# A change to a kernel

A Trainium2 kernel in Tile. Each change is traced through the code before it is run; then its result is given, and at the end why.

## The inputs

From the reference program:

~~~python
D_MODEL = 2048
BATCH = 1
SEQ = 256
DEPTH = 1
CTX_LEN = 256
GRID_W = 64
HEAD_DIM = D_MODEL // 16
N_HEADS_A = 8
N_KV_A = 2
GQA_GROUP = N_HEADS_A // N_KV_A
WINDOW = 128
BLOCK = 128
N_HEADS_B = 8
NB_ROWS = 8
NB_COLS = 16
D_FF = ((8 * D_MODEL // 3 + 255) // 256) * 256
CONV_W = 3
ROPE_BASE = 10000.0
EPS = 1e-6
NEG_INF = -1e30
W_QA = N_HEADS_A * HEAD_DIM
W_KA = N_KV_A * HEAD_DIM
W_B = N_HEADS_B * HEAD_DIM
SPLIT_WIDTHS = (W_QA, W_KA, W_KA, W_B, W_B, W_B, D_MODEL, D_MODEL)
SPLIT_POINTS = tuple(sum(SPLIT_WIDTHS[:i + 1]) for i in range(len(SPLIT_WIDTHS) - 1))
D_IN = sum(SPLIT_WIDTHS)
kernel_name = 'hybrid_dit_window_gqa_natten_convffn'
_drawn_inputs = setup_inputs
def setup_inputs(seed: int = 0) -> dict:
    key = jax.random.key(seed)
    ks = jax.random.split(key, 20)
    def nrm(k, shape, scale):
        return jax.random.normal(k, shape, jnp.float32) * scale
    def gain(k):
        return 1.0 + nrm(k, (DEPTH, D_MODEL), 0.05)
    return {
        'x': nrm(ks[0], (BATCH, SEQ, D_MODEL), 1.0),
        'c': nrm(ks[1], (BATCH, D_MODEL), 1.0),
        'ctx': nrm(ks[2], (BATCH, CTX_LEN, D_MODEL), 1.0),
        'c_ctx': nrm(ks[3], (D_MODEL,), 1.0),
        'w_mod': nrm(ks[4], (DEPTH, D_MODEL, 6 * D_MODEL), D_MODEL ** -0.5),
        'b_mod': nrm(ks[5], (DEPTH, 6 * D_MODEL), 0.01),
        'g_attn_pre': gain(ks[6]),
        'g_attn_post': gain(ks[7]),
        'g_ffn_pre': gain(ks[8]),
        'g_ffn_post': gain(ks[9]),
        'w_in': nrm(ks[10], (DEPTH, D_MODEL, D_IN), D_MODEL ** -0.5),
        'sink_a': nrm(ks[11], (DEPTH, N_HEADS_A), 1.0),
        'rpb_b': nrm(ks[12], (DEPTH, N_HEADS_B, 2 * NB_ROWS - 1, 2 * NB_COLS - 1), 0.5),
        'w_br_a': nrm(ks[13], (DEPTH, W_QA, D_MODEL), W_QA ** -0.5),
        'w_br_b': nrm(ks[14], (DEPTH, W_B, D_MODEL), W_B ** -0.5),
        'w_o': nrm(ks[15], (DEPTH, D_MODEL, D_MODEL), D_MODEL ** -0.5),
        'w_up': nrm(ks[16], (DEPTH, D_MODEL, 2 * D_FF), D_MODEL ** -0.5),
        'conv_w': nrm(ks[17], (DEPTH, CONV_W, 2 * D_FF), CONV_W ** -0.5),
        'conv_b': nrm(ks[18], (DEPTH, 2 * D_FF), 0.01),
        'w_down': nrm(ks[19], (DEPTH, D_FF, D_MODEL), D_FF ** -0.5),
    }
def setup_inputs(seed=0):
    import zlib
    import numpy as np
    out = dict(_drawn_inputs(seed))
    spreads = {}
    factors = {'b_mod': 2.933, 'sink_a': 8.0, 'conv_b': 8.0}
    for name, (base, spread) in spreads.items():
        noise = np.random.default_rng([zlib.crc32(name.encode()), seed]).standard_normal(out[name].shape)
        drawn = base * np.exp(spread * noise) if base else spread * noise
        out[name] = jnp.asarray(drawn.astype(out[name].dtype))
    for name, factor in factors.items():
        out[name] = (out[name] * factor).astype(out[name].dtype)
    return out
~~~

## The kernel

This version passes the check below. Parts that the changes do not touch are left out, as marked.

~~~python
from contextlib import ExitStack
import numpy as np
import concourse.bass as bass
import concourse.tile as tile
from concourse import mybir
from concourse._compat import with_exitstack
from concourse.masks import make_identity
F32 = mybir.dt.float32
F32R = mybir.dt.float32r
AF = mybir.ActivationFunctionType
ALU = mybir.AluOpType
P = 128
D = 2048
KT = D // P
S = 256
L = 256
T2 = S + L
HD = 128
NHA, NKVA, NHB = 8, 2, 8
GRP = NHA // NKVA
DFF = 5632
FT = DFF // P
NMOD = 96
EPS = 1e-6
NEG = -1e30
SCALE = HD ** -0.5
C_BMOD = 0
# ... lines 28 to 31 left out
C_CW = 160
C_CB = C_CW + 3 * 2 * FT
C_SINK = C_CB + 2 * FT
NCOL = C_SINK + NHA
B_V = 0
B_Q = 10
B_BR = B_Q + 16
B_WO = B_BR + 48
B_UP = B_WO + 16
B_DN = B_UP + 88
NBLK = B_DN + 44
NK1 = 6
NK2 = NKVA + NHB - NK1
ND = 4
SW = (KT - ND) * P // 4
KW = (NKVA + NHB) * P
@with_exitstack
def layer_kernel(ctx, tc, xc, xt, ccol, crow, wm_sc, wm_sd, wm_sh, wm_b, cols, wk, wkt, ws, rope, mask_a, bias_b, out):
    nc = tc.nc
    sync = nc.sync
    cp = ctx.enter_context(tc.tile_pool(name="cp", bufs=1))
    wp = ctx.enter_context(tc.tile_pool(name="wp", bufs=2))
    up = ctx.enter_context(tc.tile_pool(name="up", bufs=2))
    ps = ctx.enter_context(tc.tile_pool(name="ps", bufs=1, space=bass.MemoryType.PSUM))
    def acc(name):
        return ps.tile([P, 512], F32, tag="a", bufs=6, name=name)
    def bank(name):
        return ps.tile([P, 512], F32, tag="b", bufs=2, name=name)
    col = cp.tile([P, NCOL], F32, name="col")
    cc = cp.tile([P, KT, 32], F32, name="cc")
    ident = cp.tile([P, P], F32, name="ident")
    modx = cp.tile([P, 64], F32, name="modx")
    gcol = cp.tile([P, 2, KT], F32, name="gcol")
    bgc = cp.tile([P, KT], F32, name="bgc")
    eps = cp.tile([P, 1], F32, name="eps")
# ... lines 67 to 69 left out
    sel = cp.tile([P, 2], F32, name="sel")
    sel_ = nc.vector.tensor_reduce(
        out=sel[:], in_=ident[:].rearrange("p (j w) -> p w j", j=4)[:, 0:2, :], axis=mybir.AxisListType.X, op=ALU.add)
    c2 = col[:, C_CW : C_CW + 2 * KT].rearrange("p (k v) -> p k v", v=2)
    def warm_table(fn, nm, src):
        t = up.tile([P, 1], F32, tag="warm", bufs=1, name=f"warm_{nm}")
        return nc.scalar.activation(t[:], src, fn).ins
    cp.tile([P, 80], F32, name="rim")
# ... lines 78 to 80 left out
    x1d = tc.dram_tile([P, 2, D], F32, name="x1d")
    sild = tc.dram_tile([2 * KT, P], F32, name="sild")
    ggd = tc.dram_tile([2, KT, P], F32, name="ggd")
    shd = tc.dram_tile([2, D], F32, name="shd")
    nraw = [0]
    nmod = [0]
    def raw_block(src, shape=(P, 2048), parts=1):
        nraw[0] += 1
        r = wp.tile([P, 2048], F32, tag="raw", bufs=4, name=f"raw{nraw[0]}")
        n = int(np.prod(shape[1:]))
        v = r[:, :n]
        for q in range(0, n, n // parts):
            w = slice(q, q + n // parts) if parts > 1 else slice(None)
            sync.dma_start(out=v[:, w] if len(shape) == 2 else v.rearrange("p (a b) -> p a b", a=shape[1]), in_=src[:, w] if parts > 1 else src)
        return v
    def split(hi, lo, src, after=None):
        with ExitStack() as es:
            if after:
                es.enter_context(tc.issue_after(after[0]))
            a_ = nc.scalar.activation(hi, src, AF.Copy)
        with ExitStack() as es:
            if after:
                es.enter_context(tc.issue_after(after[1]))
            v_ = nc.vector.tensor_tensor(out=lo, in0=src, in1=hi, op=ALU.subtract)
        return a_.ins, v_.ins
    def halves(r, off, pool=None, after=None):
        n = r.shape[-1]
        b = 1 if pool else 2
        h, lo = (
            (pool or wp).tile([P, 2048 + 128], F32R, tag=f"w{q}", bufs=b, name=f"w{q}{nraw[0]}")[:, off : off + 2048]
            for q in "hl")
        for q in (slice(0, n // 2), slice(n // 2, n)):
            last[:] = split(h[:, q], lo[:, q], r[:, q], after)
        return h, lo
    srcs = [(wk[k, :, : NK1 * P], (P, NK1 * P)) for k in range(2)]
    srcs += [(wk[2 * g : 2 * g + 2, :, : NK1 * P].rearrange("k p n -> p k n"), (P, 2, NK1 * P)) for g in range(1, 8)]
    b0 = len(srcs)
    srcs += [(ws[i], (P, 2048)) for i in range(NBLK)]
    raws, parts, nblk, place, queue, last = {}, {q: None for q in range(b0)}, [b0], {}, {}, []
    def load_to(i):
        for q in range(min(i, len(srcs) - 1) + 1):
            if q not in raws:
                raws[q] = raw_block(*srcs[q])
    def split_to(i):
        load_to(i)
        for q in range(min(i, len(srcs) - 1) + 1):
            if q not in parts:
                parts[q] = halves(raws[q], 8 if q - b0 < B_Q else 0, place.get(q), queue.get(q))
    def block(ahead=2, split=True):
        i = nblk[0]
        nblk[0] += 1
        split_to(i + 1 if split else i)
        load_to(i + ahead)
        return parts[i]
    def mm2(pt, wh, wl, act, k0, n, kk0, first, last, step=P, off=0):
        for i in range(n):
            a = act[:, kk0 + i]
            w = slice((k0 + i) * step + off, (k0 + i) * step + off + P)
            nc.tensor.matmul(pt[:, :], wh[:, w], a, start=first and i == 0, stop=False, skip_group_check=True)
            nc.tensor.matmul(pt[:, :S], wl[:, w], a[:, 0], start=False, stop=last and i == n - 1, skip_group_check=True)
    def add_halves(out_, pt, nm):
        t = up.tile([P, S], F32, tag="half", bufs=2, name=f"half_{nm}")
        a_ = nc.scalar.activation(t[:], pt[:, S:], AF.Copy)
        v_ = nc.vector.tensor_tensor(out=out_, in0=pt[:, :S], in1=t[:], op=ALU.add)
        return a_.ins, v_.ins
    def rstd_of(pt, dst):
        nc.scalar.activation(dst, pt, AF.Sqrt, scale=1.0 / D, bias=eps[:, 0:1])
        return nc.vector.reciprocal(dst, dst).ins
    held, mod_end = [], [48]
    def load_mod():
        if nmod[0] + len(held) < mod_end[0]:
            held.append(raw_block(wm_b[nmod[0] + len(held)]))
    def mods(n, row, ahead=1):
        for _ in range(min(n, mod_end[0] - nmod[0])):
            if not held:
                load_mod()
            r = held.pop(0)
            j = nmod[0]
            nmod[0] += 1
            if ahead:
                load_mod()
            nc.vector.scalar_tensor_tensor(
                out=r, in0=r, scalar=1.0, in1=row, op0=ALU.mult, op1=ALU.mult, accum_out=modx[:, j : j + 1])
    def silu_row(pool, tag="crb", bufs=1, v=0, like=F32):
        r = pool.tile([P, D + (0 if like == F32 else 128)], like, tag=tag, bufs=bufs, name=f"crb{v}_{nmod[0]}")
        r = r if like == F32 else r[:, :D].bitcast(F32)
        sync.dma_start(out=r, in_=sild[v * KT : v * KT + KT].rearrange("a b -> (a b)").partition_broadcast(P))
        return r
    def gain_cols(i, j0, g0, pool):
        g = pool.tile([P, 120], F32, tag="gr", bufs=1, name=f"gr{i}")[:, :KT]
        nc.vector.tensor_tensor(
            out=g, in0=modx[:, j0 : j0 + KT], in1=col[:, C_BMOD + 32 + j0 : C_BMOD + 32 + j0 + KT], op=ALU.add)
        nc.vector.tensor_tensor(out=g, in0=g, in1=col[:, g0 : g0 + KT], op=ALU.mult)
        return g
    def gain_dram(i, g):
        pt = bank(f"ptg{i}")
        nc.tensor.transpose(pt[:KT, :P], g, ident[:])
        e = up.tile([P, P], F32, tag="half", bufs=2, name=f"ge{i}")
        nc.scalar.activation(e[:KT, :], pt[:KT, :P], AF.Copy)
        sync.dma_start(out=ggd[i], in_=e[:KT, :])
    def gain_row(i, dst):
        sync.dma_start(out=dst, in_=ggd[i].rearrange("a b -> (a b)").partition_broadcast(P))
    def keep_busy(n, nm, pt=None):
        pt = bank(f"busy_{nm}") if pt is None else pt
        for _ in range(n):
            p_ = nc.tensor.matmul(pt[:, :P], ident[:], ident[:], start=True, stop=True)
        return p_.ins
    zs = ExitStack()
    with ExitStack() as mx:
        hp = mx.enter_context(tc.tile_pool(name="hp", bufs=1))
        hh = hp.tile([P, 2, KT, 2, S], F32R, name="h")
        hx, hc = hh[:, 0], hh[:, 1]
        room = hc.rearrange("p k a s -> p (k a s)")
        ap = mx.enter_context(tc.tile_pool(name="ap", bufs=1))
        kT = ap.tile([P, NKVA + NHB, T2], F32, name="kT")
        with ExitStack() as at:
            ones = kT[:, 0, :P]
            nc.gpsimd.memset(ones, 1.0)
            def rope_of(t, which, nm):
                tr = up.tile([P, S], F32, tag="half", bufs=2, name=f"tr_{nm}")
                for a, b in ((0, 64), (64, 0)):
                    nc.scalar.activation(tr[a : a + 64, :], t[b : b + 64, :], AF.Copy)
                nc.vector.tensor_tensor(out=t, in0=t, in1=rp[which][:, 0], op=ALU.mult)
                nc.vector.tensor_tensor(out=tr[:], in0=tr[:], in1=rp[which][:, 1], op=ALU.mult)
                nc.vector.tensor_tensor(out=t, in0=t, in1=tr[:], op=ALU.add)
            kv = at.enter_context(ExitStack())
            st = kv.enter_context(ExitStack())
            hcp = st.enter_context(tc.tile_pool(name="hcp", bufs=1))
            shc = hcp.tile([P, 2, KT], F32, name="shc")
            sp = st.enter_context(tc.tile_pool(name="sp", bufs=1, side="right"))
            xn = sp.tile([P, KT, T2], F32, name="xn")
            ssq = sp.tile([P, T2], F32, tag="ssq", bufs=1, name="ssq")
            Gc = sp.tile([P, KT, 2], F32, name="Gc")
            sh0 = sp.tile([P, ND, 2], F32, name="sh0")
            rsc = {}
            def load_sc(k):
                if k < KT:
                    rsc[k] = raw_block(wm_sc[k], parts=1 if k else 2)
            def load_xn(k, n=2):
                if k < KT:
                    sync.dma_start(out=xn[:, k : k + n], in_=xc[:, k : k + n])
# ... lines 222 to 236 left out
            def narrow(k, n):
                pm = bank(f"pm{k}")
                for t in range(n):
                    for q in range(KT):
                        j = q % 4
                        nc.tensor.matmul(
                            pm[32 * j : 32 * j + 32, t * P : t * P + P], cc[:, q, :], rsc[k + t][:, q * P : q * P + P],
                            start=q < 4, stop=q >= KT - 4, skip_group_check=True)
                return pm
            def evacuated(k, n, pm):
                ev = up.tile([P, 2 * P], F32, tag="half", bufs=2, name=f"ev{k}")
                with ExitStack() as es:
                    if k == KT - 2:
                        es.enter_context(tc.issue_after(done_u[k][0]))
                    e_ = nc.scalar.activation(ev[:, : n * P], pm[:, : n * P], AF.Copy)
                if k < 5:
                    queue[k] = (e_.ins, e_.ins)
                return ev
            def scale_of(k, n, ev):
# ... lines 256 to 279 left out
                return a_.ins, v_.ins
            def first_low(after):
                for v in range(2):
                    with tc.issue_after(after):
                        v_ = nc.vector.scalar_tensor_tensor(
                            out=hh[:, v, 0, 1], in0=xn[:, 0, v * S : v * S + S], scalar=Gc[:, 0, v : v + 1], in1=hh[:, v, 0, 0],
                            op0=ALU.mult, op1=ALU.subtract)
                queue[0, 4 * P] = (done[0], v_.ins)
            sq_ = []
            def squares(k, after, behind=None):
                sq = sp.tile([P, 2, T2], F32, tag="sq", bufs=2, name=f"sq{k}")
                with tc.issue_after(after):
                    sq_[:] = [nc.scalar.activation(sq[:], xn[:, k : k + 2], AF.Square).ins]
                if k:
                    with ExitStack() as es:
                        if behind:
                            es.enter_context(tc.issue_after(behind))
                        nc.vector.tensor_tensor(out=sq[:, 0], in0=sq[:, 0], in1=sq[:, 1], op=ALU.add)
                    return nc.vector.tensor_tensor(out=ssq[:], in0=ssq[:], in1=sq[:, 0], op=ALU.add).ins
                return nc.vector.tensor_tensor(out=ssq[:], in0=sq[:, 0], in1=sq[:, 1], op=ALU.add).ins
            ru = {}
            def load_unit(u):
                if u < KT + KT // 2:
                    ru[u] = sp.tile([P, 2, T2], F32, tag="sq", bufs=2, name=f"ru{u}").rearrange("p a b -> p (a b)")
                    k = 2 * (u - KT)
                    sync.dma_start(
                        out=ru[u].rearrange("p (a b) -> p a b", a=2),
                        in_=wk[k : k + 2, :, NK1 * P :].rearrange("k p n -> p k n"))
            done_u = {}
            def unit(u):
# ... lines 310 to 314 left out
                h = wp.tile([P, 2048 + 128], F32R, tag="wh", bufs=2, name=f"ku{u}")[:, 8:]
# ... lines 316 to 324 left out
            def load_sd(t):
                if t < ND:
                    rsd[t] = sp.tile([P, D], F32, tag="sd", bufs=1, name=f"sd{t}")
                    sync.dma_start(out=rsd[t], in_=wm_sd[t])
            def dot(after=None):
                t, v = divmod(ndot[0], 2)
                ndot[0] += 1
# ... lines 332 to 341 left out
                return d_
            def keys(pk, wh, wl, o, k, part=slice(0, 3)):
                w = slice(o, o + P)
                for a, wt in ((0, wh), (0, wl), (1, wh))[part]:
                    nc.tensor.matmul(
                        pk[:], wt[:, w], hh[:, :, k, a], start=k == 0 and a == 0 and wt is wh,
                        stop=k == KT - 1 and a == 1)
# ... lines 349 to 355 left out
            for k in range(KT):
# ... lines 357 to 365 left out
                if k == 2:
                    cr = sp.tile([P, D], F32, tag="sd", bufs=1, name="cr")[: 2 * KT, :P]
# ... lines 368 to 389 left out
                for i in range(NK1):
# ... lines 391 to 414 left out
                    if k == KT - 3 and i == 3:
                        pss = bank("pss")
                        nc.tensor.matmul(pss[:], ones, ssq[:], start=True, stop=True)
                        rs = sp.tile([P, T2], F32, tag="ssq", bufs=1, name="rs")
# ... lines 419 to 422 left out
            def whole(k):
                for v in range(2):
                    h_, x_, s_ = hh[:, v, k], xn[:, k, v * S : v * S + S], shc[:, v, k : k + 1]
                    nc.scalar.activation(h_[:, 0], x_, AF.Identity, bias=s_)
                    nc.vector.scalar_tensor_tensor(
                        out=h_[:, 1], in0=x_, scalar=s_, in1=h_[:, 0], op0=ALU.add, op1=ALU.subtract)
# ... lines 429 to 431 left out
            for k in range(KT):
# ... lines 433 to 458 left out
                for i in range(k % 4 == 1, NK2):
                    keys(pk[i], *units[KT + k // 2], (k % 2) * NK2 * P + i * P, k)
                    if k == KT - 2 and i < 2:
# ... lines 462 to 464 left out
                        ev = up.tile([P, 2 * P], F32, tag="half", bufs=2, name=f"evsh{i}")
# ... lines 466 to 476 left out
                    if k == KT - 1 and i == 2:
                        pt = bank("ptsd")
                        nc.tensor.transpose(pt[: 2 * KT, :P], shc[:].rearrange("p a b -> p (a b)"), ident[:])
                        ev = up.tile([P, 2 * P], F32, tag="half", bufs=2, name="evsd")
# ... lines 481 to 489 left out
            vp = at.enter_context(tc.tile_pool(name="vp", bufs=1, side="right"))
            vv = vp.tile([P, 4, 1280], F32, name="vv")
            rowp = mx.enter_context(tc.tile_pool(name="rowp", bufs=1))
            cbp = kv.enter_context(tc.tile_pool(name="cbp", bufs=1))
            rp = [(vp, cbp)[i].tile([P, 2, S], F32, name=f"rp{i}") for i in range(2)]
# ... lines 495 to 497 left out
            for v in range(2):
                shr.append((cbp, rowp)[v].tile([P, D], F32, tag="row", name=f"shr{v}"))
                sync.dma_start(out=shr[v], in_=shd[v].partition_broadcast(P))
            junk = cbp.tile([P, D], F32, name="junk")
            kb = cbp.tile([P, NKVA + NHB, 2], F32, name="kb")
# ... lines 503 to 505 left out
            def key_bias(i):
                for v in range(2):
                    o_ = slice(v * S, v * S + S)
                    nc.scalar.activation(kT[:, i, o_], kT[:, i, o_], AF.Identity, bias=kb[:, i, v : v + 1])
                if i >= NHB:
                    rope_of(kT[:, i, :S], 1, f"k{i}")
# ... lines 512 to 551 left out
            bzp = at.enter_context(tc.tile_pool(name="bzp", bufs=1, side="right"))
            bz = bzp.tile([P, 5, S], F32, name="bz")
            sync.dma_start(out=bz[:, 0:2], in_=bias_b[0])
            nc.gpsimd.memset(bz[:, 4], 0.0)
            gq = mx.enter_context(tc.tile_pool(name="gq", bufs=3))
            sgs = {}
            order = [*range(NHA, NHA + NHB), *range(NHA)]
            def ob(hd):
                p = order.index(hd)
                return kT[:, p % NHB, p // NHB * S : p // NHB * S + S]
            at2 = at.enter_context(tc.tile_pool(name="at2", bufs=2, side="right"))
            def gate_done(j, i):
                def f(pg):
                    g = gq.tile([P, S], F32, tag=f"g{i}", name=f"g{j}_{i}")
                    add_halves(g[:], pg, f"g{j}_{i}")
                    sgs[j, i] = g
                return f
            qs, ra = {}, {}
            def q_split(hd, t):
                o = 4 * T2 + order.index(hd) % 3 * T2
                qs[hd] = room[:, o : o + T2].rearrange("p (a s) -> p a s", a=2)
                split(qs[hd][:, 0], qs[hd][:, 1], t)
            def q_rope(hd):
                if hd < NHA:
                    t = ra.pop(hd)
                    rope_of(t[:], 0, f"q{hd}")
                    q_split(hd, t[:])
            def q_done(hd):
                def f(pq):
                    qt_ = at2.tile([P, S], F32, tag="rq", bufs=1, name=f"rq{hd}")
                    if hd < NHA:
                        ra[hd] = qt_
                        add_halves(qt_[:], pq, f"q{hd}")
                    else:
                        t = up.tile([P, S], F32, tag="half", name=f"qb{hd}")
                        nc.scalar.activation(t[:], pq[:, S:], AF.Copy, scale=SCALE)
                        nc.vector.scalar_tensor_tensor(
                            out=qt_[:], in0=pq[:, :S], scalar=SCALE, in1=t[:], op0=ALU.mult, op1=ALU.add)
                        q_split(hd, qt_[:])
# ... lines 591 to 593 left out
            def fill(half):
                if half == 0:
                    n = len(todo)
                    if not n:
                        return
                    cur[:] = [block(2), acc(f"pq{n}"), todo.pop(0)]
                if cur:
                    (wh, wl), pq, done = cur
                    mm2(pq, wh, wl, hx, 8 * half, 8, 8 * half, half == 0, half == 1)
                    if half == 1:
                        done(pq)
                        cur.clear()
            pTs, sms, ks, vs = {}, {}, {}, {}
            def keys_of(hd):
                i = NHB + hd // GRP if hd < NHA else hd - NHA
                if i not in ks:
                    o = [(len(ks) % 2 * 2 + q) * T2 for q in range(2)]
                    ks[i] = [room[:, q : q + T2] for q in o]
                    split(*ks[i], kT[:, i], last)
                return ks[i]
            def vals_of(hd):
                i = hd // GRP if hd < NHA else 2 + hd - NHA
                if i not in vs:
                    o = [(12 + len(vs) % 2 * 2 + q) * T2 - 8 for q in range(2)]
                    vs[i] = [room[:, q : q + T2].rearrange("p (b d) -> p b d", b=4) for q in o]
                    split(*vs[i], vv[:, :, i * P : i * P + P], last)
                return vs[i]
            def scores(hd):
# ... lines 622 to 627 left out
                st_ = at2.tile([P, 2, 4], F32, tag="st", bufs=3, name=f"st{hd}")
                for qt in range(2):
# ... lines 630 to 633 left out
                    sm = sms[hd, qt] = at2.tile([P, T2], F32, tag="sm", bufs=4, name=f"sm{hd}_{qt}")
# ... lines 635 to 646 left out
            def transposes(hd):
                pT = pTs[hd] = room[:, 7 * T2 : 11 * T2].rearrange("p (b a s) -> p b a s", b=4, a=2)
                for qt in range(2):
                    pt = bank(f"pt{hd}_{qt}")
                    for b in range(4):
                        nc.tensor.transpose(pt[:, b * P : b * P + P], sms[hd, qt][:, b * P : b * P + P], ident[:])
                    cs = slice(qt * P, qt * P + P)
                    split(pT[:, :, 0, cs], pT[:, :, 1, cs], pt[:].rearrange("p (b q) -> p b q", b=4))
            def values(hd):
                vh, vl = vals_of(hd)
                po = acc(f"po{hd}")
                for b in range(4):
                    for q, (v_, a) in enumerate(((vh, 0), (vh, 1), (vl, 0))):
                        nc.tensor.matmul(
                            po[:, :S], v_[:, b], pTs[hd][:, b, a], start=b == 0 and q == 0, stop=b == 3 and q == 2)
                nc.scalar.activation(ob(hd), po[:, :S], AF.Copy)
            NH = NHA + NHB
# ... lines 664 to 689 left out
        zp = zs.enter_context(tc.tile_pool(name="zp", bufs=1, side="right"))
        zz = zp.tile([P, KT, 2, S], F32R, name="zz")
        br = zs.enter_context(ExitStack())
        gp = br.enter_context(tc.tile_pool(name="gp", bufs=2, side="right"))
        crb = crb[0]
        oab = hc
        def gate(j, i):
            wh, wl = block()
            pg = acc(f"pg{j}_{i}")
            mm2(pg, wh, wl, hx, 0, KT, 0, True, True)
            mods(1, crb[:])
            gate_done(j, i)(pg)
            nc.scalar.activation(sgs[j, i][:], sgs[j, i][:], AF.Sigmoid)
        for j in range(KT):
# ... lines 704 to 720 left out
            for i in range(2):
                pb = acc(f"pb{j}_{i}")
                mm2(pb, wh, wl, oab, i * 8, 8, i * 8, True, True)
                t = gp.tile([P, S], F32, tag="bt", name=f"bt{j}_{i}")
# ... lines 725 to 729 left out
    final = []
    def norm_gain(act, nk, yg, grow, ss, nm, lead, done, extra=None):
        for c in range(4):
            py = [acc(f"py_{nm}{c}_{t}") for t in range(2)]
            cs = slice(c * 512, c * 512 + 512)
            def part(wts, g, t):
                wh, wl = wts
                for kk in range(4):
                    k = 4 * g + kk
                    w = slice(kk * 512, kk * 512 + 512)
                    for q, (a, wt) in enumerate(((0, wh), (1, wh), (0, wl))):
                        p_ = nc.tensor.matmul(
                            py[t][:], act[:, k, a, t * P : t * P + P], wt[:, w],
                            start=k == 0 and q == 0, stop=k == nk - 1 and q == 2)
                final[:] = [p_.ins]
            def close(t, after=None):
                with ExitStack() as es:
                    if after:
                        es.enter_context(tc.issue_after(after))
                    nc.scalar.activation(yg[:, t, cs], py[t][:], AF.Square, accum_out=ss[:, t, c : c + 1])
                nc.vector.tensor_tensor(out=yg[:, t, cs], in0=py[t][:], in1=grow[:, cs], op=ALU.mult)
            n = nk // 4
            for g in range(n if c < 3 else n - lead):
                wts = block(3)
                for t in range(2):
                    part(wts, g, t)
                if extra:
                    extra(c, g)
            if c < 3:
                for t in range(2):
                    close(t)
                if c == 1:
                    warm_table(AF.Sqrt, nm, ss[:, 0, 0:1])
            else:
                wts, after = [], None
                for g in range(n - lead, n):
                    wts.append(block(3))
                    part(wts[-1], g, 0)
                for t in range(2):
                    if t:
                        for i, g in enumerate(range(n - lead, n)):
                            part(wts[i], g, 1)
                    close(t, after)
                    after = done(t)
        return after
    def rstd_tok(ss, r):
        nc.vector.tensor_reduce(out=r, in_=ss[:, :3], axis=mybir.AxisListType.X, op=ALU.add)
        nc.vector.tensor_scalar(out=r, in0=r, scalar1=1.0 / D, scalar2=EPS, op0=ALU.mult, op1=ALU.add)
        a_ = nc.scalar.activation(r, ss[:, 3:4], AF.Sqrt, scale=1.0 / D, bias=r)
        v_ = nc.vector.reciprocal(r, r)
        return a_.ins, v_.ins
    hs = ctx.enter_context(ExitStack())
    h2p = hs.enter_context(tc.tile_pool(name="h2p", bufs=1))
    h2 = h2p.tile([P, KT, 2, S], F32R, name="h2")
    with ExitStack() as ys:
        yp = ys.enter_context(tc.tile_pool(name="yp", bufs=1))
        x1 = yp.tile([P, 2, D], F32, name="x1")
        def beside(c, g):
            if g == 2 and c in (1, 2):
                sync.dma_start(out=x1[:, c - 1], in_=xt[:, c - 1])
            if c < 3 and g:
                mods(1, crb[:], (c, g) != (2, 3))
            if (c, g) == (2, 3):
                nc.vector.tensor_tensor(
                    out=modx[:, 16:48], in0=modx[:, 16:48], in1=col[:, C_BMOD + 48 : C_BMOD + 80], op=ALU.add)
                nc.vector.scalar_tensor_tensor(
                    out=gcol[:, 1, :], in0=modx[:, 32:48], scalar=1.0, in1=col[:, C_GPRE2 : C_GPRE2 + KT],
                    op0=ALU.add, op1=ALU.mult)
        yg = yp.tile([P, 2, D], F32, name="yg")
        grow = yp.tile([P, D], F32, name="grow")
        ss = yp.tile([P, 2, 2, 4], F32, name="ss")
        r = yp.tile([P, 2, 52], F32, name="r")
        crb = silu_row(yp)
# ... lines 803 to 805 left out
        def diagonal(n, t):
            dg[n] = yp.tile([P, P], F32, name=f"dg{n}")
            return nc.scalar.activation(dg[n][:], ident[:], AF.Copy, scale=r[:, n, t : t + 1]).ins
        def scaled(t, c0, c1, act=False):
            cs, r_ = slice(c0 * P, c1 * P), r[:, 1, t : t + 1]
            if act:
                return nc.scalar.activation(yg[:, t, cs], x1[:, t, cs], AF.Copy, scale=r_).ins
            return nc.vector.tensor_scalar(out=yg[:, t, cs], in0=x1[:, t, cs], scalar1=r_, scalar2=None, op0=ALU.mult).ins
# ... lines 814 to 851 left out
        ptx, behind = {}, []
        def turn(b, ts, js=None):
            if b not in ptx:
                ptx[b] = (acc if b % 2 else bank)(f"ptx{b}")
            for t in ts:
                for f, j in enumerate(group[b]):
                    if js and j not in js:
                        continue
                    d = ptx[b][:, f * S + t * P : f * S + t * P + P]
                    if t == 0 and b < 4:
                        nc.tensor.matmul(d, x1[:, t, j * P : j * P + P], dg[1][:], start=True, stop=True)
                    else:
                        nc.tensor.transpose(d, yg[:, t, j * P : j * P + P], ident[:])
        def split_h2(b):
            with ExitStack() as es:
                for i_ in behind:
                    es.enter_context(tc.issue_after(i_))
                behind[:] = split_tiles(b)
            return behind
        def split_tiles(b):
            for f, j in enumerate(group[b]):
                g_, s_ = gcol[:, 1, j : j + 1], modx[:, 16 + j : 17 + j]
                px = ptx[b][:, f * S : f * S + S]
                t_ = up.tile([P, S], F32, tag="half", bufs=2, name=f"h2t{j}")
# ... lines 876 to 884 left out
            return a_.ins, v_.ins
        def first_pairs(k, part=0):
            for i in range(4):
                w = slice(k % 4 * 512 + i * P, k % 4 * 512 + i * P + P)
                if part == 0:
                    mm2(pu[i], wh, wl, h2, k % 4, 1, k, False, k == KT - 1, step=512, off=i * P)
                elif part == 1:
                    for q, wt in enumerate((wh, wl)):
                        nc.tensor.matmul(pu[i][:, :S], wt[:, w], h2[:, k, 0], start=q == 0, stop=False, skip_group_check=True)
                else:
                    nc.tensor.matmul(pu[i][:, S:], wh[:, w], h2[:, k, 1], start=False, stop=False, skip_group_check=True)
        wh, wl = parts[nblk[0]]
        with tc.issue_after(p_), tc.manual_schedule(engines={mybir.EngineType.PE}):
# ... lines 898 to 914 left out
            first_pairs(0, 2)
            queue[nblk[0] + 1] = split_h2(2)[:]
            block(3)
            behind[:] = last
            turn(3, (1,))
            first_pairs(1)
            split_h2(3)
            with tc.issue_after(behind[0]):
                behind[0] = scaled(0, 12, 16, True)
            with tc.issue_after(behind[1]):
                behind[1] = scaled(1, 12, 16)
            for k in range(2, KT):
                if k % 4 == 0:
                    wh, wl = parts[nblk[0]]
                b = {5: 4, 7: 5, 8: 6, 10: 7, 12: 8}.get(k)
                if b:
                    turn(b, (0, 1))
                    split_h2(b)
                    if b % 2 == 0:
                        queue[nblk[0] + 1] = behind[:]
                        block(3)
                first_pairs(k)
            for q in range(2):
                sync.dma_start(out=x1d[:, q], in_=x1[:, q])
    fp = ctx.enter_context(tc.tile_pool(name="fp", bufs=1, side="right"))
    cv = hs.enter_context(tc.tile_pool(name="cv", bufs=2))
    crb = silu_row(cv)
    mod_end[0] = 64
    ff = fp.tile([P, FT, 2, S], F32R, name="ff")
    def evac(pu, f):
        u = cv.tile([P, S], F32, tag="u", name=f"u{f}")
        return u, add_halves(u[:], pu, f"u{f}")
    def conv(u, f, i):
        a = cv.tile([P, S], F32, tag=f"a{i}", name=f"a{f}")
        cw = [col[:, C_CW + 3 * f + q : C_CW + 3 * f + q + 1] for q in range(3)]
        nc.scalar.activation(a[:], u[:], AF.Identity, scale=cw[1], bias=col[:, C_CB + f : C_CB + f + 1])
        nc.vector.scalar_tensor_tensor(
            out=a[:, 1:], in0=u[:, : S - 1], scalar=cw[0], in1=a[:, 1:], op0=ALU.mult, op1=ALU.add)
        nc.vector.scalar_tensor_tensor(
            out=a[:, : S - 1], in0=u[:, 1:], scalar=cw[2], in1=a[:, : S - 1], op0=ALU.mult, op1=ALU.add)
        return a
    def gate(j, a, g):
        nc.scalar.activation(g[:], g[:], AF.Silu)
        nc.vector.tensor_tensor(out=a[:], in0=a[:], in1=g[:], op=ALU.mult)
        split(ff[:, j, 0], ff[:, j, 1], a[:])
    def early(j):
        gate(j, *(conv(evac(pu[2 * j + i], j + i * FT)[0], j + i * FT, i) for i in range(2)))
    late, p, aa = [lambda: early(0), lambda: late.append(lambda: early(1))], None, {}
    for j in range(2, FT + 1):
        for i in range(2):
            now, late = late, []
            if p is not None:
                j_, i_ = (j, 0) if i else (j - 1, 1)
                f = j_ + i_ * FT
                u, queue[nblk[0] + 1] = evac(p, f)
                def rest(u=u, f=f, j=j_, i=i_):
                    aa[j, i] = conv(u, f, i)
                    if i:
                        late.append(lambda: gate(j, aa.pop((j, 0)), aa.pop((j, 1))))
                now.append(rest)
            if j < FT:
                wh, wl = block(3)
            with tc.issue_after(last[0]), tc.issue_after(last[1]):
                for fn in now:
                    fn()
                mods(i if j % 2 == 0 and j > 3 else 0, crb[:])
                if (j, i) == (40, 0):
                    gr = gain_cols(1, 48, C_GPOST2, cv)
            if j == 43 and i == 0:
                gain_dram(1, gr)
            if j < FT:
                p = acc(f"pu{j}_{i}")
                mm2(p, wh, wl, h2, 0, KT, 0, True, True)
            else:
                p = None
    hs.close()
    yp = ctx.enter_context(tc.tile_pool(name="yp2", bufs=1))
    x1 = yp.tile([P, 2, D], F32, name="x1b")
    sync.dma_start(out=x1, in_=x1d)
    yg = yp.tile([P, 2, D], F32, name="yg2")
    grow = yp.tile([P, D], F32, name="grow2")
    ss = yp.tile([P, 2, 4], F32, name="ss_2")
    r = yp.tile([P, 2], F32, name="r_2")
    gain_row(1, grow)
    def finish(t):
        rstd_tok(ss[:, t], r[:, t : t + 1])
        for c in range(4):
            cs = slice(c * 512, c * 512 + 512)
            nc.vector.scalar_tensor_tensor(
                out=x1[:, t, cs], in0=yg[:, t, cs], scalar=r[:, t : t + 1], in1=x1[:, t, cs],
                op0=ALU.mult, op1=ALU.add)
            (sync if c % 2 else nc.scalar).dma_start(out=out[:, t, cs], in_=x1[:, t, cs])
    norm_gain(ff, FT, yg, grow, ss, "d", 2, finish)
def _constants():
    half = HD // 2
    n = half // 2
    inv = (np.float32(10000.0) ** (-np.arange(n, dtype=np.float32) / np.float32(n))).astype(np.float32)
    t = np.arange(S)
    cos, sin = np.empty((HD, S), np.float32), np.empty((HD, S), np.float32)
    for a, pos in ((0, t // 64), (half, t % 64)):
        ang = inv[:, None] * pos.astype(np.float32)[None, :]
        for b, sgn in ((0, -1.0), (n, 1.0)):
            cos[a + b : a + b + n] = np.cos(ang)
            sin[a + b : a + b + n] = sgn * np.sin(ang)
    sc = np.float32(SCALE)
    perm = np.concatenate([np.arange(n) + o for o in (0, half, n, half + n)])
    rope = np.ascontiguousarray(np.stack([cos * sc, sin * sc, cos, sin], axis=1)[perm]).astype(np.float32)
    q, k = np.arange(S)[:, None], np.arange(S)[None, :]
    m = np.where(np.abs(k - q) <= 128, 0.0, NEG).astype(np.float32)
    mask = np.ascontiguousarray(m.reshape(2, P, S).transpose(1, 0, 2))
    qr, qc, kr, kc = q // 64, q % 64, k // 64, k % 64
    dr = kr - qr + 7
    dc = np.clip(kc - qc, -15, 15) + 15
    st = np.clip(qc - 8, 0, 48)
    ok = (kc >= st) & (kc < st + 16)
    return rope, perm, mask, dr, dc, ok
_INS = ["xc", "xt", "ccol", "crow", "wm_sc", "wm_sd", "wm_sh", "wm_b", "cols", "wk", "wkt", "ws", "rope", "mask_a", "bias_b"]
def _layout(x, c, ctx, c_ctx, w_mod, b_mod, g_attn_pre, g_attn_post, g_ffn_pre, g_ffn_post,
            w_in, sink_a, rpb_b, w_br_a, w_br_b, w_o, w_up, conv_w, conv_b, w_down):
    f = lambda a: np.asarray(a)
    x, ctx, w_mod, w_in = f(x)[0], f(ctx)[0], f(w_mod)[0], f(w_in)[0]
    rope, perm, mask, dr, dc, ok = _constants()
    def feat(a):
        return a.T.reshape(KT, P, -1).transpose(1, 0, 2)
    def cols_of(v):
        return v.reshape(-1, P).T
    def units(w):
        k, n = w.shape
        return w.reshape(k // P, P, n // P, P).transpose(2, 1, 0, 3)
# ... lines 1044 to 1057 left out
        axis=1)
    ws = np.empty((NBLK, P, 2048), w_in.dtype)
    qa, ka, va, qb, kb, vb, ga, gb = np.split(w_in, np.cumsum([1024, 256, 256, 1024, 1024, 1024, 2048])[:7], axis=1)
    qa, ka = (a.reshape(D, -1, HD)[:, :, perm].reshape(D, -1) for a in (qa, ka))
    flat = lambda a: a.reshape(-1, P, 2048)
    o["wk"] = np.concatenate([kb, ka], axis=1).reshape(KT, P, KW)
    o["wkt"] = np.concatenate([kb, ka], axis=1).T.reshape(NKVA + NHB, P, D)
    def slabs(w, n):
        k = 2048 // n
        return w.reshape(-1, k, P, w.shape[1] // n, n).transpose(3, 0, 2, 1, 4).reshape(-1, P, 2048)
    v = np.concatenate([va, vb], axis=1)
    ws[B_V : B_V + 8] = slabs(v[:, :1024], 512)
    ws[B_V + 8 : B_Q] = slabs(v[:, 1024:], 256)
    ws[B_Q : B_Q + 8] = flat(units(qb))
    ws[B_Q + 8 : B_BR] = flat(units(qa))
    gates = np.stack([flat(units(ga)), flat(units(gb))], axis=1)
    branch = np.concatenate(
        [units(f(w_br_a)[0]).reshape(KT, P, 1024), units(f(w_br_b)[0]).reshape(KT, P, 1024)], axis=2)
    ws[B_BR : B_BR + 4] = gates[:2].reshape(4, P, 2048)
    ws[B_BR + 4 : B_BR + 6] = gates[2]
    br = ws[B_BR + 6 : B_WO - 3].reshape(KT - 3, 3, P, 2048)
    br[:, 0] = branch[:-3]
    br[:, 1:] = gates[3:]
    ws[B_WO - 3 : B_WO] = branch[-3:]
    ws[B_WO:B_UP] = slabs(f(w_o)[0], 512)
    wu = f(w_up)[0]
    first = np.concatenate([wu[:, i * P + q * DFF : i * P + q * DFF + P] for i in range(2) for q in range(2)], axis=1)
    ws[B_UP : B_UP + 4] = slabs(first, 512)
    u = flat(units(wu))
    ws[B_UP + 4 : B_DN : 2] = u[2:FT]
    ws[B_UP + 5 : B_DN : 2] = u[FT + 2 :]
    ws[B_DN:] = slabs(f(w_down)[0], 512)
    o["ws"] = ws
    o["rope"], o["mask_a"] = rope, mask
    bias = np.where(ok[None], f(rpb_b)[0][:, dr, dc], np.float32(NEG)).astype(np.float32)
    o["bias_b"] = bias.reshape(NHB, 2, P, S).transpose(0, 2, 1, 3)
    return {k: np.ascontiguousarray(o[k]) for k in _INS}
def kernel(**inputs):
    import concourse.bacc as _bacc
    import concourse.tile as _tile
    from concourse import mybir as _mybir
    from concourse.bass_utils import run_bass_kernel_spmd as _run
    nc = _bacc.Bacc("TRN2", target_bir_lowering=False, num_devices=1, dynamic_dma_scratch_size=2048)
    laid = _layout(**inputs)
    arrays, args = {}, []
    for name in _INS:
        a = laid[name]
        arrays[f"in_{name}_dram"] = a
        args.append(nc.dram_tensor(f"in_{name}_dram", a.shape, _mybir.dt.from_np(a.dtype), kind="ExternalInput").ap())
    args.append(nc.dram_tensor("out_0_dram", (P, 2, D), _mybir.dt.from_np(np.dtype("float32")), kind="ExternalOutput").ap())
    with _tile.TileContext(nc) as tc:
        layer_kernel(tc, *args)
    r = _run(nc, [arrays], core_ids=[0])
    got = r.results[0]["out_0_dram"]
    return np.ascontiguousarray(got.transpose(1, 0, 2).reshape(1, S, D))
~~~

## The check

Each version is built for the chip and then run in the instruction-level simulator with its race detector on. The run must end, and the outputs must be finite and agree with the reference within bounds. A version can fail by a data race, a semaphore race, a deadlock, NaN or inf, wrong values, a read of memory that it has not written, or a refusal by the build. The simulator fills memory that was never written with NaN and refuses most reads of bytes that still belong to an earlier tile. Tile gives a tile its slot at its first write; tiles of one tag take their slots in the order in which the code first writes them, while other ready work may be reordered; a deadlock over slots is found when the kernel is built.

## Change 1, to the kernel above

~~~diff
--- before.py
+++ after.py
@@ -45,6 +45,12 @@
 ND = 4
 SW = (KT - ND) * P // 4
 KW = (NKVA + NHB) * P
+J0, NS = 28, 6
+SEQ = "DSDDSDDSDDSDDSDDSDDDDD"
+def direct_tile(j):
+    return j if j < J0 else j - 2 * NS
+def is_folded(j):
+    return J0 <= j < J0 + 2 * NS
 @with_exitstack
 def layer_kernel(ctx, tc, xc, xt, ccol, crow, wm_sc, wm_sd, wm_sh, wm_b, cols, wk, wkt, ws, rope, mask_a, bias_b, out):
     nc = tc.nc
@@ -121,11 +127,28 @@
         for q in range(min(i, len(srcs) - 1) + 1):
             if q not in raws:
                 raws[q] = raw_block(*srcs[q])
+    folding = []
+    def folded(r):
+        sl = [slice(i * 512, i * 512 + 512) for i in range(4)]
+        h, lo = (
+            wp.tile([P, 2048 + 128], F32R, tag=f"w{q}", bufs=2, name=f"w{q}{nraw[0]}")[:, :2048] for q in "hl")
+        th, tl = (folding[0].tile([P, 2048], F32R, tag=f"t{q}", bufs=1, name=f"t{q}{nraw[0]}") for q in "hl")
+        for q in (sl[1], slice(1024, 2048)):
+            split(h[:, q], lo[:, q], r[:, q])
+        for o, a, b, op in ((2, 2, 0, ALU.subtract), (0, 0, 1, ALU.subtract), (1, 2, 1, ALU.add), (3, 3, 1, ALU.subtract)):
+            nc.vector.tensor_tensor(out=r[:, sl[o]], in0=r[:, sl[a]], in1=r[:, sl[b]], op=op)
+        for q in (slice(0, 1024), slice(1024, 2048)):
+            split(th[:, q], tl[:, q], r[:, q])
+        return (h, lo), (th, tl)
     def split_to(i):
         load_to(i)
         for q in range(min(i, len(srcs) - 1) + 1):
             if q not in parts:
-                parts[q] = halves(raws[q], 8 if q - b0 < B_Q else 0, place.get(q), queue.get(q))
+                d = q - b0 - B_DN
+                if d >= 0 and SEQ[d % len(SEQ)] == "S":
+                    parts[q] = folded(raws[q])
+                else:
+                    parts[q] = halves(raws[q], 8 if q - b0 < B_Q else 0, place.get(q), queue.get(q))
     def block(ahead=2, split=True):
         i = nblk[0]
         nblk[0] += 1
@@ -938,14 +961,16 @@
                 sync.dma_start(out=x1d[:, q], in_=x1[:, q])
     fp = ctx.enter_context(tc.tile_pool(name="fp", bufs=1, side="right"))
     cv = hs.enter_context(tc.tile_pool(name="cv", bufs=2))
-    crb = silu_row(cv)
     mod_end[0] = 64
-    ff = fp.tile([P, FT, 2, S], F32R, name="ff")
+    fs = fp.tile([P, NS, 2, 7, P], F32R, name="fs")
+    ff = fp.tile([P, FT - 2 * NS, 2, S], F32R, name="ff")
+    crb = ff[:, FT - 2 * NS - 4 :].rearrange("p k a s -> p (k a s)").bitcast(F32)
+    sync.dma_start(out=crb, in_=sild[0:KT].rearrange("a b -> (a b)").partition_broadcast(P))
     def evac(pu, f):
         u = cv.tile([P, S], F32, tag="u", name=f"u{f}")
         return u, add_halves(u[:], pu, f"u{f}")
     def conv(u, f, i):
-        a = cv.tile([P, S], F32, tag=f"a{i}", name=f"a{f}")
+        a = cv.tile([P, S], F32, tag=f"a{i}", bufs=3 - i, name=f"a{f}")
         cw = [col[:, C_CW + 3 * f + q : C_CW + 3 * f + q + 1] for q in range(3)]
         nc.scalar.activation(a[:], u[:], AF.Identity, scale=cw[1], bias=col[:, C_CB + f : C_CB + f + 1])
         nc.vector.scalar_tensor_tensor(
@@ -956,7 +981,26 @@
     def gate(j, a, g):
         nc.scalar.activation(g[:], g[:], AF.Silu)
         nc.vector.tensor_tensor(out=a[:], in0=a[:], in1=g[:], op=ALU.mult)
-        split(ff[:, j, 0], ff[:, j, 1], a[:])
+        if not is_folded(j):
+            d = direct_tile(j)
+            split(ff[:, d, 0], ff[:, d, 1], a[:])
+            return
+        p, odd = divmod(j - J0, 2)
+        w = (1 + odd) * P
+        hi, lo = (fs[:, p, q].rearrange("p i t -> p (i t)") for q in range(2))
+        split(hi[:, odd * P : odd * P + w], lo[:, odd * P : odd * P + w], a[:, :w])
+        if not odd:
+            first[:] = [a]
+            return
+        a0, a1 = first[0][:, :P], first[0][:, P:]
+        t = cv.tile([P, 4 * P], F32, tag="st", bufs=1, name=f"st{p}")
+        t_ = [t[:, i * P : i * P + P] for i in range(4)]
+        for o, x, y, op in (
+            (t_[2], a0, a1, ALU.subtract), (t_[0], a1, a[:, P:], ALU.add), (t_[1], t_[0], a0, ALU.subtract),
+            (t_[3], a[:, :P], t_[1], ALU.subtract)):
+            nc.vector.tensor_tensor(out=o, in0=x, in1=y, op=op)
+        split(hi[:, 3 * P :], lo[:, 3 * P :], t[:])
+    first = []
     def early(j):
         gate(j, *(conv(evac(pu[2 * j + i], j + i * FT)[0], j + i * FT, i) for i in range(2)))
     late, p, aa = [lambda: early(0), lambda: late.append(lambda: early(1))], None, {}
@@ -977,7 +1021,7 @@
             with tc.issue_after(last[0]), tc.issue_after(last[1]):
                 for fn in now:
                     fn()
-                mods(i if j % 2 == 0 and j > 3 else 0, crb[:])
+                mods(i if j % 2 == 0 and j > 3 else 0, crb)
                 if (j, i) == (40, 0):
                     gr = gain_cols(1, 48, C_GPOST2, cv)
             if j == 43 and i == 0:
@@ -989,22 +1033,106 @@
                 p = None
     hs.close()
     yp = ctx.enter_context(tc.tile_pool(name="yp2", bufs=1))
-    x1 = yp.tile([P, 2, D], F32, name="x1b")
-    sync.dma_start(out=x1, in_=x1d)
-    yg = yp.tile([P, 2, D], F32, name="yg2")
-    grow = yp.tile([P, D], F32, name="grow2")
     ss = yp.tile([P, 2, 4], F32, name="ss_2")
     r = yp.tile([P, 2], F32, name="r_2")
-    gain_row(1, grow)
+    yp.tile([P, 110], F32, name="rim2")
+    folding.append(yp)
+    x1 = fs[:].rearrange("p k a i t -> p (k a i t)")[:, : 2 * D].bitcast(F32).rearrange("p (a d) -> p a d", a=2)
     def finish(t):
         rstd_tok(ss[:, t], r[:, t : t + 1])
         for c in range(4):
             cs = slice(c * 512, c * 512 + 512)
             nc.vector.scalar_tensor_tensor(
-                out=x1[:, t, cs], in0=yg[:, t, cs], scalar=r[:, t : t + 1], in1=x1[:, t, cs],
+                out=yg[:, t, cs], in0=yg[:, t, cs], scalar=r[:, t : t + 1], in1=x1[:, t, cs],
                 op0=ALU.mult, op1=ALU.add)
-            (sync if c % 2 else nc.scalar).dma_start(out=out[:, t, cs], in_=x1[:, t, cs])
-    norm_gain(ff, FT, yg, grow, ss, "d", 2, finish)
+            (sync if c % 2 else nc.scalar).dma_start(out=out[:, t, cs], in_=yg[:, t, cs])
+    first_wts = block(3)
+    yg = yp.tile([P, 2, D], F32, name="yg2")
+    grow = yp.tile([P, D], F32, name="grow2")
+    gain_row(1, grow)
+    down = [j for j in range(FT) if not is_folded(j)]
+    for h in range(2):
+        c0, c1 = 2 * h, 2 * h + 1
+        cs = [slice(c * 512, c * 512 + 512) for c in (c0, c1)]
+        C = {(t, 0): acc(f"c{c0}_{t}") for t in range(2)}
+        X = {1: bank(f"x{h}1"), 6: bank(f"x{h}6"), 5: acc(f"x{h}5"), 7: acc(f"x{h}7")}
+        C.update({(t, 1): acc(f"c{c1}_{t}") for t in range(2)})
+        begun = set()
+        def product(pt, a, wh, wl, w, k, stop=False):
+            for q, (i, wt) in enumerate(((0, wh), (1, wh), (0, wl))):
+                nc.tensor.matmul(
+                    pt[:], a(i), wt[:, w], start=k not in begun, stop=stop and q == 2, skip_group_check=True)
+                begun.add(k)
+        def direct(wts, g, c, t):
+            for kk in range(4):
+                j = direct_tile(down[4 * g + kk])
+                product(
+                    C[t, c], lambda i: ff[:, j, i, t * P : t * P + P], *wts, slice(kk * 512, kk * 512 + 512), (t, c),
+                    stop=g == 7 and kk == 3)
+        def fold(wts, p):
+            (wh, wl), (th, tl) = wts
+            sl = [slice(i * 512, i * 512 + 512) for i in range(4)]
+            A = lambda n: lambda i: fs[:, p, i, n]
+            end = p == NS - 1
+            product(X[1], A(0), wh, wl, sl[1], 1, end)
+            product(C[0, 0], A(1), wh, wl, sl[3], (0, 0))
+            product(C[0, 1], A(6), wh, wl, sl[2], (0, 1))
+            product(X[5], A(3), th, tl, sl[0], 5, end)
+            product(X[6], A(4), th, tl, sl[1], 6, end)
+            product(X[7], A(5), th, tl, sl[2], 7, end)
+            product(C[1, 0], A(2), th, tl, sl[3], (1, 0))
+        def add(out_, a, b):
+            nc.vector.tensor_tensor(out=out_, in0=a, in1=b, op=ALU.add)
+        def close(t, c, part, after=None):
+            y = yg[:, t, cs[c]]
+            if part:
+                add(y, C[t, c][:], y)
+            with ExitStack() as es:
+                if after:
+                    es.enter_context(tc.issue_after(after))
+                nc.scalar.activation(
+                    C[t, c][:] if part else y, y if part else C[t, c][:], AF.Square, accum_out=ss[:, t, c0 + c : c0 + c + 1])
+            nc.vector.tensor_tensor(out=y, in0=y if part else C[t, c][:], in1=grow[:, cs[c]], op=ALU.mult)
+        def sums_1():
+            nc.scalar.activation(yg[:, 0, cs[0]], X[1][:], AF.Copy)
+            add(yg[:, 1, cs[1]], X[6][:], yg[:, 0, cs[0]])
+            add(yg[:, 1, cs[0]], X[7][:], yg[:, 1, cs[1]])
+        def sums_2():
+            add(yg[:, 0, cs[1]], X[5][:], yg[:, 1, cs[1]])
+            add(yg[:, 1, cs[1]], X[5][:], yg[:, 1, cs[0]])
+        late, d, f, lead = [], 0, 0, 2 * h
+        for n, kind in enumerate(SEQ[: len(SEQ) - lead]):
+            wts = first_wts if h == n == 0 else block(3)
+            if late:
+                late.pop(0)()
+            if kind == "S":
+                fold(wts, f)
+                f += 1
+                if f == NS:
+                    late = [sums_1, sums_2, lambda: close(0, 0, True), lambda: close(1, 0, True)]
+                    if h:
+                        sync.dma_start(out=x1, in_=x1d)
+                        late[2:] = [lambda: (close(0, 0, True), add(C[1, 1][:], C[1, 1][:], yg[:, 1, cs[1]]), close(1, 0, True))]
+            else:
+                for t in range(2):
+                    direct(wts, d % 8, d // 8, t)
+                d += 1
+            if h == 0 and n == 4:
+                warm_table(AF.Sqrt, "d", ss[:, 0, 0:1])
+        if h == 0:
+            for t in range(2):
+                close(t, 1, True)
+        else:
+            wts, after = [], None
+            for g in range(8 - lead, 8):
+                wts.append(block(3))
+                direct(wts[-1], g, 1, 0)
+            for t in range(2):
+                if t:
+                    for i, g in enumerate(range(8 - lead, 8)):
+                        direct(wts[i], g, 1, 1)
+                close(t, 1, t == 0, after)
+                after = finish(t)
 def _constants():
     half = HD // 2
     n = half // 2
@@ -1086,7 +1214,18 @@
     u = flat(units(wu))
     ws[B_UP + 4 : B_DN : 2] = u[2:FT]
     ws[B_UP + 5 : B_DN : 2] = u[FT + 2 :]
-    ws[B_DN:] = slabs(f(w_down)[0], 512)
+    wd = f(w_down)[0].reshape(FT, P, D)
+    down = [j for j in range(FT) if not is_folded(j)]
+    d = slabs(wd[down].reshape(-1, D), 512).reshape(2, 16, P, 2048)
+    for h in range(2):
+        n, g = iter(range(16)), iter(range(NS))
+        for i, kind in enumerate(SEQ):
+            if kind == "D":
+                ws[B_DN + h * len(SEQ) + i] = d[h, next(n)]
+            else:
+                j = J0 + 2 * next(g)
+                a, b = (wd[k][:, h * 1024 : h * 1024 + 1024].reshape(P, 2, 512) for k in (j, j + 1))
+                ws[B_DN + h * len(SEQ) + i] = np.concatenate([a[:, 1], a[:, 0], b[:, 1], b[:, 0]], axis=1)
     o["ws"] = ws
     o["rope"], o["mask_a"] = rope, mask
     bias = np.where(ok[None], f(rpb_b)[0][:, dr, dc], np.float32(NEG)).astype(np.float32)
~~~

### Trace

1. The diff, hunk by hunk.
   - Constants: `J0, NS = 28, 6`, `SEQ`, `direct_tile` and `is_folded`.
   - `folded` and `split_to`: an "S" down block gets `wh`/`wl` slots plus `th`/`tl` from `folding[0]`. Raw `r` is rewritten in place.
   - FFN pools: `fs` is new, `ff` shrinks to 32 tiles, `crb` becomes a view of ff tiles 28..31, and `a0` gets 3 buffers.
   - `gate`: folded tiles go to `fs`, using tag `st`. `mods` takes `crb` as an AP.
   - Tail: `norm_gain` is replaced by a two-half loop over 8 PSUM banks. `x1` becomes a view of `fs`, `finish` writes `yg`, and `warm_table` moves.
   - `_layout`: the down weights are reordered to match `SEQ`.

2. `SEQ` has 22 letters, with S at 1, 4, 7, 10, 13, 16, so there are 6 S and 16 D. Two halves give 44 blocks, which equals `NBLK - B_DN`. Direct tiles number 44 - 12 = 32. `direct_tile(27)` is 27, and `direct_tile(40)` to `direct_tile(43)` give 28 to 31, inside `ff`. Per half, 32/4 = 8 groups times 2 columns make 16 D blocks. This closes.

3. Is the algebra right? Packed slots are sl0 = B01, sl1 = B00, sl2 = B11, sl3 = B10. The in-place sequence gives r2 = B11-B01, r0 = B01-B00, r1 = B11-B01+B00 and r3 = B10-r1. In `gate`, index 0 is A00, 1 is A01, 2 is A11, 3 is A10+A11, 4 is that minus A00, 5 is A00-A10, and 6 is A01 minus index 4. `fold` then forms the seven Winograd products. `sums_1` makes U2 = X1+X6 and U3 = U2+X7. `sums_2` makes U4 = U2+X5 and U7 = U3+X5. C00 = X1+A01·B10, C01 = U4+S4·B11, C10 = U3+A11·r3, and C11 = U7. All agree.

4. Are unwritten bytes of `h` read? `folded` splits only `sl[1]` and `1024:2048`. `fold` reads `wh`/`wl` at sl1, sl2 and sl3 only, and `th`/`tl` are split in full. No unwritten part is touched. The first S split occurs inside `first_wts = block(3)`, through `split_to(i + 1)`, after `folding.append(yp)`. The last up block splits only d = 0, a D.

5. Does `crb` collide with `ff`? It covers tiles 28..31, first written by `gate` for j = 40. The 16 mods from 48 to 64 run at j = 4, 6, ..., 34, so the last read of `crb` precedes that write in code order and is tracked on the same tile. The width 4·2·256 = 2048 is `D`.

6. Does the even tile survive for the pair? The order is conv a0(j), gate(j), conv a0(j+1), gate(j+1), which reads both. Two are live out of 3 slots. This closes.

7. Space in the up phase, in bytes per partition. Printed `cp` tiles are about 5472, `wp` is 32768 + 34816 = 67584, `up` is 2080, `h2` is 32768, `cv` is 2048+3072+2048+2048+480 = 9696, and `fp` is 43008+65536 = 108544. The sum is 226144. The active size in the Trainium skill's page on SBUF is 229376, and less the 2048 bytes of `dynamic_dma_scratch_size` that leaves about 227,300. The margin is about 1,200, less anything allocated in lines left out near `cp`, so it is thin but not exceeded by printed lines. The down phase is 75136 + 108544 + 41472 = 225152.

8. PSUM: `C` takes 4 `acc` slots, X5 and X7 take 2, and X1 and X6 take both `bank` slots, for 8 banks. Can half 1 start? X1, X6, X7 and X5 are released by `sums_1` and `sums_2` (n = 17, 18). C00 and C10 go at n = 19, 20, and the others at the closing `close(t, 1, True)`. All precede half 1 in code. There is no slot cycle.

9. Accumulation: `start=k not in begun` starts each bank once. C[0,0] sees `stop` at n = 11, yet folds at 13 and 16 still add with `start=False`. The Trainium skill's PSUM page says `last_mm` has no observable effect, so the sum continues. In half 1, `add(C[1, 1][:], C[1, 1][:], yg[:, 1, cs[1]])` at n = 19 writes by VectorE in the middle of a group. The bits are already set by n = 12, so matmuls afterwards accumulate onto the seed. It has one PSUM input, and fp32 is legal.

10. `x1` over `fs`: `sync.dma_start(out=x1, in_=x1d)` follows the sixth fold of half 1, the last reader of `fs`. `finish` reads `x1` after it. In half 1, the loop covers n = 0..19 with 14 D, and the tail does g = 6 and 7 of column 1. `wts` then holds two blocks in two slots. This closes.

11. The moved read: `if h == 0 and n == 4: warm_table(AF.Sqrt, "d", ss[:, 0, 0:1])`. Who writes `ss[:, 0, 0]` first? `ss = yp.tile([P, 2, 4], F32, name="ss_2")` is a fresh tile. Its only writers are `accum_out=ss[:, t, c0 + c : c0 + c + 1]` in `close`. In half 0, `late` is filled at n = 16, and its pops are n = 17 `sums_1`, n = 18 `sums_2`, n = 19 `close(0, 0, True)`. So column 0 of token half 0 is first written at n = 19, fifteen blocks after the read.

12. Could something else fill it? The tail is printed whole: no memset and no DMA names `ss`, and `rstd_tok` runs only in `finish` in half 1. The removed `norm_gain` path called `warm_table` at `c == 1`, after `close(t)` had run for c = 0 and 1, so its source was written. The new call keeps that source but comes before any write. Reordering cannot help, since a read before a write in code is ordered as such. The `warm` result is never consumed, so final values would be unharmed, but the ACT instruction itself reads bytes with no owner.

13. Weighing: algebra, slots, banks and aliasing close. Space is thin, with a part left out. The certain fault on every schedule is the Sqrt warm-up reading `ss[:, 0, 0:1]` before its first write. The forecast is a failure as a read of memory never written, met at block 4 of the first half.

Verdict before the run: it reads memory that it has not written, or goes out of bounds (chance of passing: 6 in 100).

### Result

The version read memory that it had not written, or went out of bounds.

~~~text
RuntimeError: Attempt to read data for sbuf tensor ss_2_11808 (id: 1269) accessed memory that's potentially conflicting with
  - h2_6462 (line 806, id: 635)
~~~

## Trying a fix

Step 11 of the trace already found this fault: the tensor `ss_2_11808` in the message is the tile `ss_2`, whose column 0 has no writer before the moved `warm_table` call, so the bytes still count as those of `h2_6462`. The warm-up needs a source that is already written; `ident` is one.

~~~diff
--- before.py
+++ after.py
@@ -1119,5 +1119,5 @@
                 d += 1
             if h == 0 and n == 4:
-                warm_table(AF.Sqrt, "d", ss[:, 0, 0:1])
+                warm_table(AF.Sqrt, "d", ident[:, 0:1])
         if h == 0:
             for t in range(2):
~~~

`ident` lives in `cp` for the whole kernel, was read by earlier transposes and holds only 0 and 1, so the square root is finite. The call stays at block 4, adds no bytes, and its `warm` result is unread. Without `ss` as source it may be scheduled earlier, which changes no value. The remaining risk is a fault behind this one, above all the VectorE add into `C[1, 1]` in the middle of its group. Chance of passing: 88 in 100.

The patched version passed the check.

The pass confirms the cause: only the source changed. The patch cures the fault, because the activation now reads a tile that is already written; it was not run on a chip. That `ident` is filled rests on a left-out line, though the printed import of `make_identity` and the transposes support it. The patch does not bring back the order behind `close` that the kernel before the change had, so the warm-up may be scheduled before any write to `ss`. By the code, moving the call to n = 20, with `ss` kept, would also do, since column 0 of token half 0 is written at n = 19; that was not run.

## Why change 1 failed

The rule is the checker's, as the message shows: most reads through a new tile of bytes left by an earlier tile are refused until that tile has written them, even for a discarded result. Before the change, the order of the code protected the read: `norm_gain` calls `warm_table` after `close` has filled the column.

On a chip, the activation would read leftover bytes into the `warm` tile, whose value no printed line uses. A stale operand harms no output, so only the checker objects as far as the code shows; not run on a chip.

The trace in hindsight. The forecast was right. Steps 11 and 12 decided it: the first places the first write of column 0 fifteen blocks after the read, and the second excludes any other writer. The recount agrees. Step 13 says "never written", while the message names bytes still held by an earlier tile; step 12's "bytes with no owner" is false for the same reason. Step 7 rested on left-out lines, with a margin of about 1,200; that the run got as far as the read settles that the build fits. The pass of the patched version bears out the algebra, banks and aliasing of steps 3, 8, 9 and 10 within the check.

To carry over. When reads or writes are reordered, check for each read, a table warm-up or other dummy read included, that the bytes it names have been written through that tile before its new position, even if its result is discarded.
